# A change to a kernel

A Trainium2 kernel in Tile for eight cores. Each change is traced through the code before it is run; then its result is given, and at the end why.

## The inputs

From the reference program:

~~~python
D_MODEL = 1024
BATCH = 1
SEQ = 512
DEPTH = 1
PLE_DIM = 256
M_HEADS = 4
M_HEAD_DIM = 128
M_WIDTH = M_HEADS * M_HEAD_DIM
M_CONV = 4
M_CHUNK = 64
DA_HEADS = 4
DA_HEAD_DIM = 64
DA_V_DIM = 2 * DA_HEAD_DIM
DA_QK_WIDTH = DA_HEADS * 2 * DA_HEAD_DIM
DA_WIDTH = DA_HEADS * DA_V_DIM
Q_BLOCK = 128
REL_BUCKETS = 32
REL_MAX_DIST = 128
D_FF = 2816
FFN_CONV = 3
N_BRANCHES = 2
EPS = 1e-6
NEG_BIG = -1e30
SPLITS = (M_WIDTH, M_WIDTH, M_WIDTH, M_WIDTH, M_HEADS, M_HEADS,
          DA_QK_WIDTH, DA_QK_WIDTH, DA_WIDTH, N_BRANCHES * D_MODEL)
IN_COLS = sum(SPLITS)
kernel_name = "hybrid_mlstm_diffattn_convffn_block"
_first_inputs = setup_float32
~~~

The reference program's inputs, by name, type and shape, before any split over the cores:

~~~text
x: bfloat16 [1, 512, 1024]
p: bfloat16 [1, 1, 512, 256]
rel_bias: bfloat16 [32, 4]
norm_mix_g: bfloat16 [1, 1024]
w_in: bfloat16 [1, 1024, 5640]
b_if: bfloat16 [1, 8]
m_conv_w: bfloat16 [1, 4, 1024]
m_conv_b: bfloat16 [1, 1024]
m_norm_g: bfloat16 [1, 512]
da_lambda: bfloat16 [1, 4, 64]
da_norm_g: bfloat16 [1, 512]
w_br_m: bfloat16 [1, 512, 1024]
w_br_d: bfloat16 [1, 512, 1024]
w_out: bfloat16 [1, 1024, 1024]
norm_ffn_g: bfloat16 [1, 1024]
w_up: bfloat16 [1, 1024, 5632]
ffn_conv_w: bfloat16 [1, 3, 5632]
ffn_conv_b: bfloat16 [1, 5632]
w_down: bfloat16 [1, 2816, 1024]
norm_ple_g: bfloat16 [1, 1024]
w_ple_gate: bfloat16 [1, 1024, 1024]
w_ple: bfloat16 [1, 256, 1024]
norm_final_g: bfloat16 [1024]
~~~

## The kernel

This version passes the check below. Parts that the changes do not touch are left out, as marked.

~~~python
import math
import numpy as np
import concourse.bass as bass
from concourse import mybir
from concourse.kernels.custom_comms.operand import get_peer_info
from concourse.libnrt import ArmIdentity
from concourse.kernels.custom_comms import mesh
F32 = mybir.dt.float32
BF = mybir.dt.bfloat16
H = mybir.dt.float16
A = mybir.ActivationFunctionType
O = mybir.AluOpType
X = mybir.AxisListType.X
G8 = [list(range(8))]
EPS = 1e-6
YS = 0.125
AS = 0.0625
HS = 0.0625
def input_shard_spec():
    return {"p": (None, None, ("core_a", "core_b", "hbm"), None)}
def _buckets():
    n = np.arange(512)
    me = 16
    nf = np.maximum(n, 1).astype(np.float32)
    large = me + (np.log(nf / np.float32(me)) / np.float32(math.log(128 / me)) * np.float32(16)).astype(np.int32)
    large = np.minimum(large, 31)
    return np.where(n < me, n, large)
def kernel(tc, ins, outs):
    nc = tc.nc
    V, S, P, T, SY = nc.vector, nc.scalar, nc.gpsimd, nc.tensor, nc.sync
# ... lines 31 to 53 left out
    bscr = nc.dram_tensor("bscr", [128 * 640], BF, kind="Internal")
    from contextlib import ExitStack
    ctx = ExitStack()
    with ctx:
        sb = ctx.enter_context(tc.sbuf_pool(name="sb", bufs=1))
        sm = ctx.enter_context(tc.sbuf_pool(name="sm", bufs=1))
        def tl(shape, dt, name, tag=None):
            return sb.tile(shape, dt, name=name, tag=tag or name)
        def ld(dst, src):
            SY.dma_start(out=dst, in_=src)
# ... lines 64 to 71 left out
        onerow = tl([1, 512], H, "onerow")
# ... lines 73 to 78 left out
        kbf = tl([128, 128], BF, "kbf")
        w_in = ins["w_in"][0].rearrange("(k p) c -> p k c", p=128)
        wmix = tl([128, 8, 512], BF, "wmix")
        wg = tl([128, 8, 256], BF, "wg")
# ... lines 83 to 91 left out
        wbr = tl([128, 8, 1024], BF, "wbr")
        wo = tl([128, 8, 1024], BF, "wo")
        wu = tl([128, 8, 704], BF, "wu")
        wd = tl([128, 3, 1024], BF, "wd")
        wpg = tl([128, 8, 1024], BF, "wpg")
        wpl = tl([128, 2, 1024], BF, "wpl")
        hT = tl([128, 8, 512], H, "hT")
        sendY = tl([128, 8, 64], H, "sendY")
        recvY = tl([128, 8, 64], H, "recvY")
        sendG = tl([128, 8, 128], H, "sendG")
        recvG = tl([128, 8, 128], H, "recvG")
        idb = tl([8, 8], BF, "idb")
        gmix = tl([8, 128], BF, "gmix")
        gmixB = tl([128, 8, 128], BF, "gmixB")
        id16, sel16, idA = k16[:, 0:128], k16[:, 128:192], k16[:, 192:320]
        id32, blk32, tri32 = k32[:, 0:128], k32[:, 128:256], k32[:, 256:384]
        msk32 = k32[:, 384:512]
        idbf = kbf[:]
        w8 = tl([128, 8, 8], BF, "w8")
        b8 = tl([128, 8], BF, "b8")
        cwr = tl([8, 128], BF, "cwr")
        cbr = tl([1, 2, 128], BF, "cbr")
        gm = tl([128, 128], BF, "gm")
        bv = tl([128, 640], BF, "bv", "x1")
        BT = tl([128, 512], BF, "BT", "x1g")
        lv = tl([128, 4, 64], BF, "lv")
        gd = tl([128, 128], BF, "gd")
        rbB = tl([33, 128], BF, "rbB")
        wif = tl([128, 8, 2], BF, "wif")
        bif32 = tl([128, 2], F32, "bif32")
        cw = tl([128, 8], F32, "cw")
        dg = tl([128, 8, 128], H, "dg", "act")
        h4 = pid & 3
        off = h4 * 128 + ((pid >> 2) & 1) * 2056
        ET = mybir.EngineType
        tiny = tl([128, 1], F32, "tiny")
        S.activation(tiny[:], expo[:, 0:1], A.Ln, scale=-2.0)
        with tc.manual_schedule(engines={ET.SP}):
            ld(xt[:, 0, :], ins["x"][0, 0:128, :])
            ld(k16[:], c16d[:, :])
            ld(gmix[:], ins["norm_mix_g"][0].rearrange("(k p) -> k p", p=128))
            for i in range(1, 4):
                ld(xt[:, i, :], ins["x"][0, i * 128:(i + 1) * 128, :])
            ld(ohs[:], ohd[:, :])
            ld(rb[0:32, :], ins["rel_bias"][:, bass.ds(h4, 1)])
        def ldmix(j):
            ld(wmix[:, :, j * 128:(j + 1) * 128], w_in[:, :, bass.ds(off + j * 512, 128)])
        wo_d = ins["w_out"][0].rearrange("(k p) c -> p k c", p=128)
        def ldwo(b):
            ld(wo[:, b * 2:b * 2 + 2, :], wo_d[:, b * 2:b * 2 + 2, :])
        def ldrest():
            bigs = [lambda j=j: ld(wg[:, :, j * 128:(j + 1) * 128], w_in[:, :, bass.ds(pid * 128 + 3592 + j * 1024, 128)]) for j in range(2)]
            for b, nm in enumerate(("w_br_m", "w_br_d")):
                for q in range(2):
                    bigs.append(lambda b=b, nm=nm, q=q: ld(wbr[:, b * 4 + q * 2:b * 4 + q * 2 + 2, :], ins[nm][0].rearrange("(k p) c -> p k c", p=128)[:, q * 2:q * 2 + 2, :]))
            bigs += [lambda b=b: ldwo(b) for b in range(3)]
            smalls = []
# ... lines 149 to 162 left out
        def dummies(pw, n):
            for _ in range(n):
                T.matmul(pw[:], wz[:, 0:128], wz[:], start=True, stop=True)
        def phase1(sp, ps0, pv):
            pw = ps0.tile([128, 512], F32, name="pw")
            pb = [ps0.tile([128, 512], F32, name=f"pb{j}") for j in range(2)]
            sts, xns, pts = [], [], []
            for i in range(4):
                sts.append(sp.tile([128, 4], F32, name=f"st{i}"))
                xns.append(sp.tile([128, 1024], H, name=f"xn{i}"))
            def sq(i):
                junk = sp.tile([128, 1024], BF, name="junk")
                S.activation(junk[:], xt[:, i, :], A.Square, accum_out=sts[i][:, 0:1])
            def stat(i):
                st = sts[i]
                V.tensor_scalar(st[:, 1:2], st[:, 0:1], 1.0 / 1024, EPS, O.mult, O.add)
                P.tensor_tensor(st[:, 2:3], st[:, 1:2], expo[:, 0:1], O.pow)
            def xn(i):
                V.tensor_scalar(xns[i][:], xt[:, i, :], sts[i][:, 2:3], None, O.mult)
            def tr(i):
                pt = ps0.tile([128, 8, 128], H, name="pt", bufs=2)
                for k in range(8):
                    T.transpose(pt[:, k, :], xns[i][:, k * 128:(k + 1) * 128], id16)
                pts.append(pt)
            def ev(i):
                V.tensor_tensor(hT[:, :, i * 128:(i + 1) * 128], pts[i][:], gmixB[:], O.mult)
            for i in range(4):
                sq(i)
            V.tensor_copy(idb[:], id16[0:8, 0:8])
            dummies(pw, 5)
            pg = ps0.tile([128, 8], BF, name="pg")
            T.transpose(pg[:], gmix[:], idb[:])
            gmT = sp.tile([128, 8], BF, name="gmT")
            V.tensor_copy(gmT[:], pg[:])
            dummies(pw, 5)
            stat(0)
            V.tensor_copy(gmixB[:], gmT[:].unsqueeze(2).broadcast_to([128, 8, 128]))
            xn(0)
            tr(0)
# ... lines 202 to 206 left out
            ev(0)
            V.tensor_copy(rbB[:], rb[:].broadcast_to([33, 128]))
            T.matmul(pb[0][:], rbB[:], ohs[:, 0:512], start=True, stop=True)
            T.matmul(pb[1][:, 0:128], rbB[:], ohs[:, 512:640], start=True, stop=True)
            S.copy(bv[:, 0:512], pb[0][:])
            S.copy(bv[:, 512:640], pb[1][:, 0:128])
            stat(3)
            xn(2)
            tr(2)
            ev(1)
            vproj(pv, 0)
            pcw = ps0.tile([128, 8], BF, name="pcw", tag="pg")
            T.transpose(pcw[:], cwr[:], idb[:])
            S.copy(cw[:], pcw[:])
            for j in range(8):
                S.activation(dg[:, j, :], id16, A.Copy, scale=cw[:, j:j + 1])
            xn(3)
            tr(3)
            vproj(pv, 1)
            for j in range(2):
                V.tensor_copy(wif[:, :, j:j + 1], w8[:, :, bass.ds(h4 + 4 * j, 1)])
                V.tensor_copy(bif32[:, j:j + 1], b8[:, bass.ds(h4 + 4 * j, 1)])
            ev(2)
            vproj(pv, 2)
            ev(3)
        def vproj(pv, tt):
            for k in range(8):
                T.matmul(pv[:, tt, :], hT[:, k, tt * 128:(tt + 1) * 128], wmix[:, k, 256:384], start=k == 0, stop=k == 7)
        def gmm(pgt, b, s4):
            s = b * 4 + s4
            for k in range(8):
                T.matmul(pgt[0:64, s4, :], hT[:, k, s * 64:(s + 1) * 64], wg[:, k, 0:128], start=k == 0, stop=k == 7)
                T.matmul(pgt[64:128, s4, :], hT[:, k, s * 64:(s + 1) * 64], wg[:, k, 128:256], start=k == 0, stop=k == 7)
        def gact(sp, pgt, b, E):
            tg = sp.tile([128, 4, 128], F32, name="tg", bufs=2)
            S.activation(tg[:], pgt[:], A.Tanh, scale=0.5)
            E.tensor_scalar(sendG[:, b * 4:b * 4 + 4, :], tg[:], 1.0, 0.5, O.add, O.mult)
        def mlstm():
            with tc.tile_pool(name="psm", bufs=1, space=bass.MemoryType.PSUM) as ps, tc.sbuf_pool(name="spm", bufs=1) as sp:
                pq_ = lambda name, shape, dt=F32: ps.tile(shape, dt, name=name, tag="pq", bufs=2)
                small = lambda name, shape, dt=F32: ps.tile(shape, dt, name=name, tag="small")
                pv = gv
                pre = [sp.tile([128, 515], H, name=f"pre{j}") for j in range(2)]
                v1 = sp.tile([128, 4, 129], H, name="v1")
                lfp = sp.tile([128, 4], F32, name="lfp")
                dt_ = sp.tile([128, 1], F32, name="dt_")
                for j in range(2):
                    V.memset(pre[j][:, 0:3], 0.0)
                V.memset(v1[:, :, 128:129], 1.0)
                V.memset(lfp[:, 0:1], 0.0)
                def pifm(tts):
                    for tt in tts:
                        for k in range(8):
                            T.matmul(pif[:, tt, :], hT[:, k, tt * 128:(tt + 1) * 128], wif[:, k, :], start=k == 0, stop=k == 7)
# ... lines 261 to 263 left out
                z = sp.tile([128, 4], F32, name="z")
                V.tensor_scalar(z[:], pif[:, :, 1], bif32[:, 1:2], None, O.add)
                nz = sp.tile([128, 4], F32, name="nz")
                V.scalar_tensor_tensor(nz[:], z[:], -1.0, z[:], O.mult, O.min)
                az = sp.tile([128, 4], F32, name="az")
                P.tensor_tensor(az[:], ebase[:], nz[:], O.pow)
                S.activation(az[:], az[:], A.Ln, bias=1.0)
                iz = sp.tile([128, 4], F32, name="iz")
                V.tensor_scalar(iz[:], pif[:, :, 0], bif32[:, 0:1], None, O.add)
                S.activation(dt_[:], az[:, 0:1], A.Tanh)
                def proj(pq, j, ks):
                    for k in ks:
                        T.matmul(pq[:], wmix[:, k, j * 128:(j + 1) * 128], hT[:, k, :], start=k == 0, stop=k == 7)
# ... lines 277 to 279 left out
                lf = sp.tile([128, 4], F32, name="lf")
                V.scalar_tensor_tensor(lf[:], z[:], 0.0, az[:], O.min, O.subtract)
                V.tensor_copy(lfp[:, 1:2], lf[:, 0:1])
                V.tensor_tensor(lfp[:, 2:3], lf[:, 0:1], lf[:, 1:2], O.add)
                V.tensor_tensor(lfp[:, 3:4], lfp[:, 2:3], lf[:, 2:3], O.add)
                vproj(pv, 3)
                S.copy(v1[:, :, 0:128], pv[:])
                pq1 = pq_("pq1", [128, 512])
                proj(pq1, 1, range(2))
                pF = small("pF", [128, 4])
                T.matmul(pF[:], tri32, lf[:], start=True, stop=False)
                T.matmul(pF[:], ones32[:], lfp[:], start=False, stop=True)
                Fs = sp.tile([128, 4], F32, name="Fs")
                V.tensor_copy(Fs[:], pF[:])
                ng = sp.tile([128, 4], F32, name="ng")
# ... lines 295 to 299 left out
                nMr = sp.tile([1, 512], F32, name="nMr")
                V.tensor_tensor_scan(nMr[:], pgr[:], zrow[:], 0.0, O.min, O.min)
                g = sp.tile([128, 4], F32, name="g")
                V.tensor_scalar(g[:], ng[:], -1.0, None, O.mult)
                proj(pq1, 1, range(5, 8))
                S.copy(pre[1][:, 3:515], pq1[:])
                def conv(j):
                    pc = pq_("pc", [128, 512])
                    T.matmul(pc[:], cbr[:, j, :], onerow[:], start=True, stop=False)
                    for t in range(4):
                        T.matmul(pc[:], dg[:, j * 4 + t, :], pre[j][:, t:t + 512], start=False, stop=t == 3)
                    return pc
                def silu(j, pc):
                    th = sp.tile([128, 512], F32, name="th", bufs=2)
                    S.activation(th[:], pc[:], A.Tanh, scale=0.5)
                    q2 = sp.tile([128, 512], H, name=f"q2{j}")
                    V.scalar_tensor_tensor(q2[:], th[:], 1.0, pc[:], O.add, O.mult)
                    return q2
                pc0 = conv(0)
                pc1 = conv(1)
                pM = gv2[:].rearrange("p a b -> p (a b)")
                T.matmul(pM, ones32[0:1, :], nMr[:], start=True, stop=True)
                q2 = silu(0, pc0)
                k2 = silu(1, pc1)
                pMt = small("pMt", [128, 4])
                for tt in range(4):
                    T.transpose(pMt[:, tt:tt + 1], nMr[:, tt * 128:(tt + 1) * 128], id32[0:1, 0:1])
                Ds = [sp.tile([128, 512 - 128 * st], H, name=f"D{st}") for st in range(4)]
                nMd = sp.tile([128, 4, 128], F32, name="nMd")
                V.tensor_tensor(nMd[:], gv2[:], msk32.unsqueeze(1).broadcast_to([128, 4, 128]), O.add)
                def dexp(st):
                    if st < 3:
                        S.activation(Ds[st][:, 128:], pM[:, (st + 1) * 128:512], A.Exp, bias=g[:, st:st + 1])
                def dexpd(st):
                    S.activation(Ds[st][:, 0:128], nMd[:, st, :], A.Exp, bias=g[:, st:st + 1])
                dexp(0)
                dexpd(0)
                dexp(1)
                dexpd(1)
                dexp(2)
                dexpd(2)
                dexpd(3)
                em = sp.tile([128, 4], F32, name="em")
                V.tensor_tensor(em[:], pMt[:], Fs[:], O.subtract)
                S.activation(em[:], em[:], A.Exp, scale=2.0)
                cc = (1.0 / (0.5 * YS)) ** 2
                V.tensor_scalar(em[:], em[:], cc * EPS, None, O.mult)
                Ps = []
                def score(st):
                    L = 512 - 128 * st
                    pS = pq_("pS", [128, 512])
                    T.matmul(pS[:, 0:L], k2[:, st * 128:(st + 1) * 128], q2[:, st * 128:512], start=True, stop=True)
                    Pt = sp.tile([128, L], H, name=f"P{st}")
                    V.scalar_tensor_tensor(Pt[:], pS[:, 0:L], 128 ** -0.5 / 4, Ds[st][:], O.mult, O.mult)
                    Ps.append(Pt)
                po = ps.tile([128, 4, 128], F32, name="po", tag="md")
                def oproj(tt):
                    for k in range(8):
                        T.matmul(po[:, tt, :], hT[:, k, tt * 128:(tt + 1) * 128], wmix[:, k, 384:512], start=k == 0, stop=k == 7)
                num = [ps.tile([128, 2, 256], F32, name=f"num{j}", tag=f"num{j}") for j in range(2)]
                rs = sp.tile([128, 4], F32, name="rs")
                dn = sp.tile([128, 4], F32, name="dn")
                ss = sp.tile([128, 4], F32, name="ss")
                dd = sp.tile([128, 4], F32, name="dd")
                def nums(j):
                    for tt in (2 * j, 2 * j + 1):
                        for st in range(tt + 1):
                            T.matmul(num[j][:, tt - 2 * j, 0:129], Ps[st][:, (tt - st) * 128:(tt - st + 1) * 128], v1[:, st, :], start=st == 0, stop=st == tt)
                    for tt in (2 * j, 2 * j + 1):
                        jq = sp.tile([128, 128], F32, name="jq", bufs=2)
                        S.activation(jq[:], num[j][:, tt - 2 * j, 0:128], A.Square, accum_out=ss[:, tt:tt + 1])
                    c = slice(2 * j, 2 * j + 2)
                    V.tensor_scalar(dd[:, c], num[j][:, :, 128], cc * EPS, None, O.mult)
                    V.tensor_tensor(dn[:, c], num[j][:, :, 128], dd[:, c], O.mult)
                    V.tensor_tensor(dn[:, c], dn[:, c], em[:, c], O.max)
                    V.scalar_tensor_tensor(ss[:, c], ss[:, c], cc / 128, dn[:, c], O.mult, O.add)
                    P.tensor_tensor(rs[:, c], ss[:, c], expo[:, c], O.pow)
                score(0)
                oproj(0)
                score(1)
                oproj(1)
                score(2)
                oproj(2)
                score(3)
                nums(0)
                oproj(3)
                tho = sp.tile([128, 4, 128], F32, name="tho")
                S.activation(tho[:], po[:], A.Tanh, scale=0.5)
                nums(1)
                sgo = sp.tile([128, 4, 128], H, name="sgo")
                V.scalar_tensor_tensor(sgo[:], tho[:], 1.0, gm[:].unsqueeze(1).broadcast_to([128, 4, 128]), O.add, O.mult)
                for s4 in range(4):
                    gmm(gv, 0, s4)
                gmm(gv2, 1, 0)
                py = small("py", [128, 512], H)
                for tt in range(4):
                    y = sp.tile([128, 128], H, name="y", bufs=4)
                    V.scalar_tensor_tensor(y[:], num[tt // 2][:, tt % 2, 0:128], rs[:, tt:tt + 1], sgo[:, tt, :], O.mult, O.mult)
                    if tt == 2:
                        gmm(gv2, 1, 1)
                    T.transpose(py[:, tt * 128:(tt + 1) * 128], y[:], id16)
                gact(sp, gv, 0, P)
                V.tensor_copy(sendY[:], py[:].rearrange("p (s r) -> p s r", s=8))
                gmm(gv2, 1, 2)
                gmm(gv2, 1, 3)
        def diffattn():
            with tc.tile_pool(name="psd", bufs=1, space=bass.MemoryType.PSUM) as ps, tc.sbuf_pool(name="spd", bufs=1) as sp:
                lam = sp.tile([128, 1], F32, name="lam")
                pv = gv
                dl = sp.tile([128, 1], F32, name="dl")
                S.activation(dl[:], expo[:, 0:1], A.Exp)
                dv = sp.tile([128, 4, 128], H, name="dv")
                qT = sp.tile([128, 512], H, name="qT")
                kT = sp.tile([128, 512], H, name="kT")
                for j in range(2):
                    pq = ps.tile([128, 512], F32, name="pqd", tag=f"s{j+1}", bufs=2)
# ... lines 416 to 425 left out
                lp = sp.tile([128, 2, 64], F32, name="lp")
                lvv = lv[:].rearrange("p (a b) d -> p a b d", b=2)
                V.tensor_tensor(lp[:], lvv[:, :, 0, :], lvv[:, :, 1, :], O.mult)
                ls = sp.tile([128, 2], F32, name="ls")
# ... lines 430 to 433 left out
                def sbias(tt):
                    L = 128 * (tt + 1)
                    p12 = []
                    for j in range(2):
                        pS = ps.tile([128, 512], F32, name=f"pS{j}", tag=f"s{j+1}", bufs=2)
                        T.matmul(pS[:, 0:L], id16, BT[:, 512 - L:512], start=True, stop=False)
                        p12.append(pS)
                    return p12
                def smm(tt, p12=None):
                    L = 128 * (tt + 1)
                    p12 = p12 or sbias(tt)
                    for j in range(2):
                        T.matmul(p12[j][:, 0:L], qT[j * 64:j * 64 + 64, tt * 128:(tt + 1) * 128], kT[j * 64:j * 64 + 64, 0:L], start=False, stop=True)
                    return p12
                def smax(tt, p12):
                    L = 128 * (tt + 1)
                    nm = sp.tile([128, 2], F32, name="nm", bufs=4)
                    l12 = sp.tile([128, 2], F32, name="l12", bufs=4)
                    es = []
                    for j in range(2):
                        V.tensor_reduce(nm[:, j:j + 1], p12[j][:, 0:L], X, O.max, negate=True)
                        e = sp.tile([128, 512], H, name=f"e{j}", bufs=4)
                        S.activation(e[:, 0:L], p12[j][:, 0:L], A.Exp, bias=nm[:, j:j + 1], accum_out=l12[:, j:j + 1])
                        es.append(e)
                    return es, l12
                def diag(l12):
                    r12 = sp.tile([128, 2], F32, name="r12", bufs=4)
                    V.reciprocal(r12[:], l12[:])
                    dd = sp.tile([128, 2, 128], H, name="dd", bufs=2)
                    V.tensor_scalar(dd[:, 0, :], id16, r12[:, 0:1], None, O.mult)
                    V.tensor_scalar(dd[:, 1, :], id16, r12[:, 1:2], lam[:], O.mult, O.mult)
                    return dd
                def probT(tt, es, dd):
                    pa = ps.tile([128, 512], F32, name="pa", tag="pa")
                    for st in range(tt + 1):
                        c = slice(st * 128, (st + 1) * 128)
                        for j in range(2):
                            T.matmul(pa[:, c], es[j][:, c], dd[:, j, :], start=j == 0, stop=j == 1)
                    return pa
                pos = ps.tile([128, 4, 128], F32, name="pos")
                def evT(tt, pa):
                    L = 128 * (tt + 1)
                    aT = sp.tile([128, 512], H, name="aT", bufs=2)
                    V.tensor_copy(aT[:, 0:L], pa[:, 0:L])
                    return aT
                def av(tt, aT):
                    po = pos[:, tt, :]
                    for st in range(tt + 1):
                        T.matmul(po, aT[:, st * 128:(st + 1) * 128], dv[:, st, :], start=st == 0, stop=st == tt)
                    return po
                def ssq(po):
                    jk = sp.tile([128, 128], F32, name="jk", bufs=2)
                    ss = sp.tile([128, 2], F32, name="ssd", bufs=4)
                    S.activation(jk[:], po, A.Square, accum_out=ss[:, 0:1])
                    return ss
                def srs(ss):
                    V.tensor_scalar(ss[:, 0:1], ss[:, 0:1], cc / 128, cc * EPS, O.mult, O.add)
                    P.tensor_tensor(ss[:, 1:2], ss[:, 0:1], expo[:, 0:1], O.pow)
                def fin_y(po, ss):
                    y = sp.tile([128, 128], H, name="yd", bufs=4)
                    V.scalar_tensor_tensor(y[:], po, ss[:, 1:2], gd[:], O.mult, O.mult)
                    return y
                p3 = smm(3)
                p2 = smm(2)
                e3, l3 = smax(3, p3)
                e2, l2 = smax(2, p2)
                gmm(gv, 0, 0)
                gmm(gv, 0, 1)
                gmm(gv, 0, 2)
                d3 = diag(l3)
                p1 = smm(1)
                pa3 = probT(3, e3, d3)
                e1, l1 = smax(1, p1)
                a3 = evT(3, pa3)
                p0 = smm(0)
                d2 = diag(l2)
                gmm(gv, 0, 3)
                o3 = av(3, a3)
                pa2 = probT(2, e2, d2)
                gact(sp, gv, 0, P)
                e0, l0 = smax(0, p0)
                ss3 = ssq(o3)
                a2 = evT(2, pa2)
                d1 = diag(l1)
                srs(ss3)
                gmm(gv2, 1, 0)
                o2 = av(2, a2)
                pa1 = probT(1, e1, d1)
                ss2 = ssq(o2)
                a1 = evT(1, pa1)
                d0 = diag(l0)
                srs(ss2)
                y3 = fin_y(o3, ss3)
                gmm(gv2, 1, 1)
                o1 = av(1, a1)
                pa0 = probT(0, e0, d0)
                ss1 = ssq(o1)
                a0 = evT(0, pa0)
                srs(ss1)
                y2 = fin_y(o2, ss2)
                o0 = av(0, a0)
                gmm(gv2, 1, 2)
                ss0 = ssq(o0)
                srs(ss0)
                y1 = fin_y(o1, ss1)
                y0 = fin_y(o0, ss0)
                py = ps.tile([128, 512], H, name="pyy", tag="s1", bufs=2)
                for tt, y in ((3, y3), (2, y2), (1, y1), (0, y0)):
                    T.transpose(py[:, tt * 128:(tt + 1) * 128], y[:], id16)
                V.tensor_copy(sendY[:], py[:].rearrange("p (s r) -> p s r", s=8))
                gmm(gv2, 1, 3)
        order = {ET.SP, ET.PE, ET.DVE, ET.Activation}
        psg = ctx.enter_context(tc.tile_pool(name="psg", bufs=1, space=bass.MemoryType.PSUM))
        gv = psg.tile([128, 4, 128], F32, name="gv", tag="gv")
        gv2 = psg.tile([128, 4, 128], F32, name="gv2", tag="gv2")
        with tc.tile_pool(name="ps0", bufs=1, space=bass.MemoryType.PSUM) as ps0, tc.sbuf_pool(name="sp0", bufs=1) as sp0:
            with tc.manual_schedule(engines=order):
                ldmix(2)
                for jj in range(2):
                    ld(cwr[jj * 4:jj * 4 + 4, :], ins["m_conv_w"][0][:, bass.ds(h4 * 128 + 512 * jj, 128)])
                ld(w8[:], w_in[:, :, 2048:2056])
                ld(b8[:], ins["b_if"][0:1, :].broadcast_to([128, 8]))
                ldmix(0)
                for jj in range(2):
                    ld(cbr[:, jj, :], ins["m_conv_b"][0:1, bass.ds(h4 * 128 + 512 * jj, 128)])
                phase1(sp0, ps0, gv)
                ld(bscr[:].rearrange("(p f) -> p f", p=128), bv[:])
                ldmix(1)
                ld(k32[:], c32d[:, :])
                ld(BT[:], bass.AP(bscr, 127, [[639, 128], [1, 512]]))
                ldmix(3)
                ld(lv[:], ins["da_lambda"][0:1].broadcast_to([128, 4, 64]))
                ld(kbf[:], cbd[:, :])
                ld(gd[:], ins["da_norm_g"][0:1, bass.ds(h4 * 128, 128)].broadcast_to([128, 128]))
                ld(gm[:], ins["m_norm_g"][0:1, bass.ds(h4 * 128, 128)].broadcast_to([128, 128]))
                ldrest()
        side = [ArmIdentity(k, n=128).logical % 8 >= 4 for k in range(128)]
        alike, span = [], {0}
        for x in range(1, 128):
            if x not in span and all(side[k] == side[k ^ x] for k in range(128)):
                alike.append(x)
                span |= {y ^ x for y in span}
        order1 = {ET.PE, ET.DVE, ET.Activation}
        for arm in tc.SwitchCoreId([ET.SP, ET.PE, ET.DVE, ET.Activation, ET.Pool], n=128, alike=alike):
            with tc.manual_schedule(engines=order1):
                if side[arm]:
                    diffattn()
                else:
                    mlstm()
        with tc.manual_schedule(engines=order1):
            gact(sm, gv2, 1, V)
        with tc.collective(replica_groups=G8, shared_outs=[recvY[:], recvG[:]], sems=2) as cc_:
            for c, (rv, sd) in enumerate(((recvY, sendY), (recvG, sendG))):
                cc_.remote_dma_broadcast_einops(rv[:], sd[:], remote_sem=cc_.sems[c], rearrange="R P S F -> S P R F")
            for c, rv in enumerate((recvY, recvG)):
                cc_.wait_inc(cc_.sems[c], 16, acquire=[rv[:]])
        ps2_ = ctx.enter_context(tc.tile_pool(name="ps2", bufs=1, space=bass.MemoryType.PSUM))
        class ps2:
            @staticmethod
            def tile(shape, dt, name, tag=None, bufs=None):
                if tag in ("small", "pw2"):
                    return psg.tile(shape, dt, name=name, tag={"small": "gv", "pw2": "gv2"}[tag])
                return ps2_.tile(shape, dt, name=name, tag=tag, **({"bufs": bufs} if bufs else {}))
        pw2 = ps2.tile([128, 512], F32, name="pw2", tag="pw2")
        def warm(n, rhs):
            for _ in range(n):
                T.matmul(pw2[:], wz[:, 0:128], rhs, start=True, stop=True)
        big = lambda name, w=512: ps2.tile([128, w], F32, name=name, tag="big", bufs=5)
        dgl = tl([128, 1], F32, "dgl")
        S.activation(dgl[:], recvY[:, 0, 0:1], A.Gelu_apprx_tanh)
        order3 = {ET.PE, ET.DVE, ET.Activation}
        mt = [(0, 128), (128, 128), (256, 96), (352, 128), (480, 128), (608, 96)]
        fcw = tl([128, 6, 4], F32, "fcw")
# ... lines 607 to 609 left out
        gr = tl([128, 512], F32, "gr")
        ir1 = sm.tile([128, 1], F32, name="ir1")
        with tc.manual_schedule(engines=order3):
            pfc = ps2.tile([128, 6, 4], BF, name="pfc", tag="small")
            for i, (c0, cn) in enumerate(mt):
                T.transpose(pfc[0:cn, i, :], fcr[:, c0:c0 + cn], idb[0:4, 0:4])
            ppT = ps2.tile([128, 2, 64], BF, name="ppT", tag="tr")
            for k in range(2):
# ... lines 618 to 620 left out
            for i in (3, 0, 4, 1, 5, 2):
                cn = mt[i][1]
                if i < 3:
                    V.tensor_scalar(fcw[0:cn, i, :], pfc[0:cn, i, :], AS, None, O.mult)
                else:
                    V.tensor_copy(fcw[0:cn, i, :], pfc[0:cn, i, :])
            for t in range(3):
                V.tensor_scalar(dgv[0:96, t, :], id16[0:96, :], fcw[0:96, 2, t:t + 1], None, O.mult)
            V.tensor_copy(wo[0:1, 6, 0:1], recvG[0:1, 0, 0:1])
            V.tensor_copy(wu[0:1, 0:1, 0:1], recvG[0:1, 0:1, 0:1])
        w_up = ins["w_up"][0].rearrange("(k p) c -> p k c", p=128)
        wdn = ins["w_down"][0]
        with tc.manual_schedule(engines={mybir.EngineType.SP}):
            ldwo(3)
            for kq in range(2):
                for j in range(2):
                    ld(wu[:, kq * 4:kq * 4 + 4, j * 352:(j + 1) * 352], w_up[:, kq * 4:kq * 4 + 4, bass.ds(pid * 352 + 2816 * j, 352)])
        prod = tl([128, 1024], H, "prod")
        mxT = tl([128, 8, 64], H, "mxT")
        pmx = [ps2.tile([128, 4, 64], F32, name=f"pmx{i}", tag=("tr", "small")[i]) for i in range(2)]
        x1 = tl([128, 512], F32, "x1")
        x1g = tl([128, 512], F32, "x1g")
        st1 = sm.tile([128, 4], F32, name="st1")
# ... lines 644 to 648 left out
        jk = sm.tile([128, 256], F32, name="jkr", bufs=2)
        hv = lambda t: [t[:, 0:256], t[:, 256:512]]
        def rstd(st, halves, shadow):
            pst = ps2.tile([128, 1], F32, name="pst", tag="small")
            for c in range(2):
                S.activation(jk[:], halves[c], A.Square, accum_out=st[:, c:c + 1])
                T.matmul(pst[:], blk32, st[:, c:c + 1], start=c == 0, stop=c == 1)
            shadow()
            V.tensor_scalar(st[:, 2:3], pst[:], 1.0 / 1024, EPS, O.mult, O.add)
            P.tensor_tensor(st[:, 3:4], st[:, 2:3], expo[:, 0:1], O.pow)
            return st[:, 3:4]
        with tc.manual_schedule(engines=order3):
# ... lines 661 to 684 left out
            ph2 = [ps2.tile([128, 256], H, name=f"ph2{c}", tag=("tr", "small")[c]) for c in range(2)]
# ... lines 686 to 696 left out
        with tc.collective(replica_groups=G8, shared_outs=[recv2[0][:], recv2[1][:]], sems=2) as cc_:
            for c in range(2):
                cc_.remote_dma_broadcast_einops(recv2[c][:], send2[c][:], remote_sem=cc_.sems[c], repeat="R p f -> S p R f")
            for c in range(2):
                cc_.wait_inc(cc_.sems[c], 16, acquire=[recv2[c][:]])
        act = tl([128, 3, 512], H, "act")
        V.tensor_copy(gple[0:1, 0:1], recv2[1][0:1, 0, 0:1])
        V.tensor_copy(wpg[0:1, 0:1, 0:1], recv2[1][0:1, 0:1, 0:1])
        with tc.manual_schedule(engines={mybir.EngineType.SP}):
# ... lines 706 to 715 left out
        def upk(pu, part, i, ks):
            cn = mt[i][1]
            c0 = part * 352 + mt[i][0]
            for kk in ks:
                j, h = kk // 2, kk % 2
                T.matmul(pu[0:cn, :], wu[:, h * 4 + j, c0:c0 + cn], recv2[j // 2][:, :, (j % 2) * 128 + h * 64:(j % 2) * 128 + h * 64 + 64], start=kk == 0, stop=kk == 7)
        def up(part, i):
            pu = big("pu")
            upk(pu, part, i, range(8))
            return pu
        def convdve(pu, mi, cn):
            yg = sm.tile([128, 512], F32, name="yg", bufs=3)
            S.activation(yg[0:cn, :], pu[0:cn, :], A.Identity, scale=fcw[0:cn, mi, 2:3], bias=fcw[0:cn, mi, 3:4])
            V.scalar_tensor_tensor(yg[0:cn, 1:512], pu[0:cn, 0:511], fcw[0:cn, mi, 1:2], yg[0:cn, 1:512], O.mult, O.add)
            V.scalar_tensor_tensor(yg[0:cn, 2:512], pu[0:cn, 0:510], fcw[0:cn, mi, 0:1], yg[0:cn, 2:512], O.mult, O.add)
            return yg
        send3 = [tl([128, 8, 256], H, f"send3{c}", "wmix" if c == 0 else "wg") for c in range(2)]
        recv3 = [tl([128, 8, 256], H, f"recv3{c}", "xt" if c == 0 else None) for c in range(2)]
        def down(pd, s, c, i):
            cn = mt[i][1]
            for h in range(2):
                o = h * 512 + c * 256
                T.matmul(pd[h * 64:(h + 1) * 64, :], act[0:cn, i, s * 64:(s + 1) * 64], wd[0:cn, i, o:o + 256], start=i == 0, stop=i == 2)
        def dstore(pd, s, c):
            if s % 2:
                V.tensor_copy(send3[c][:, s, :], pd[:])
            else:
                S.copy(send3[c][:, s, :], pd[:])
        vp = sm.tile([128, 514], H, name="vp")
        V.memset(vp[:, 0:2], 0.0)
        with tc.manual_schedule(engines={ET.PE}):
# ... lines 747 to 750 left out
            for i in range(3):
# ... lines 752 to 754 left out
                gel = sm.tile([128, 512], H, name="gel", bufs=2)
# ... lines 756 to 771 left out
            for q in range(2):
                pvc = ps2.tile([128, 256], F32, name=f"pvc{q}", tag=("tr", "small")[q])
# ... lines 774 to 785 left out
        with tc.collective(replica_groups=G8, shared_outs=[recv3[0][:], recv3[1][:]], sems=2) as cc_:
            for c in range(2):
                cc_.remote_dma_broadcast_einops(recv3[c][:], send3[c][:], remote_sem=cc_.sems[c], rearrange="R P S F -> S P R F")
            for c in range(2):
                cc_.wait_inc(cc_.sems[c], 16, acquire=[recv3[c][:]])
        hg = tl([128, 512], H, "hg", "h2")
        hgT = tl([128, 512], H, "hgT")
        base = tl([128, 512], F32, "base")
        st2 = sm.tile([128, 4], F32, name="st2")
        sc2 = sm.tile([128, 1], F32, name="sc2")
# ... lines 796 to 798 left out
        st3 = sm.tile([128, 4], F32, name="st3")
        fin = tl([128, 512], BF, "fin")
        with tc.manual_schedule(engines=order3):
# ... lines 802 to 805 left out
            phg = [ps2.tile([128, 256], H, name=f"phg{c}", tag=("tr", "pw2")[c]) for c in range(2)]
            pst = ps2.tile([128, 1], F32, name="pst2", tag="small")
            pz2 = [big("pz2", 256) for _ in range(2)]
            def plemm(c, j0):
                for jj in (j0, j0 + 1):
                    for kh in range(2):
                        for h in range(2):
                            o = h * 512 + c * 256
                            T.matmul(pz2[c][h * 64:(h + 1) * 64, :], hgT[:, jj * 128 + kh * 64:jj * 128 + kh * 64 + 64], wpg[:, kh * 4 + jj, o:o + 256], start=jj == 0 and kh == 0, stop=jj == 3 and kh == 1)
            def sum2(c):
                for r in range(8):
                    T.matmul(px2[c][:], idA, recv3[c][:, r, :], start=False, stop=r == 7)
                V.tensor_tensor(hv(hg)[c], px2[c][:], hv(gr)[c], O.mult)
                S.activation(jk[:], px2[c][:], A.Square, accum_out=st2[:, c:c + 1])
            def hgt(c):
                for j in range(2):
                    T.transpose(phg[c][:, j * 128:(j + 1) * 128], hg[:, (2 * c + j) * 128:(2 * c + j + 1) * 128], id16)
                V.tensor_copy(hv(hgT)[c], phg[c][:])
                V.tensor_tensor(hv(base)[c], px2[c][:], hv(pwh)[c], O.add)
            def psum2(c):
                T.matmul(pst[:], blk32, st2[:, c:c + 1], start=c == 0, stop=c == 1)
# ... lines 827 to 854 left out
        with tc.collective(replica_groups=G8, shared_outs=[near[:], far[:]], sems=2) as cc_:
            for arm in tc.SwitchCoreId([ET.Pool], n=128):
# ... lines 857 to 861 left out
                else:
                    cc_.wait_entry_barrier(synchronizes=[near[:], far[:]])
                    for g, buf in enumerate((near, far)):
                        total = sum(bin(get_peer_info(place[arm.logical + q], arm.pa).peer_dma_mask).count("1") for q in range(max(1, g * 4), g * 4 + 4))
                        cc_.wait_inc(cc_.sems[g], total, acquire=[buf[:]])
        ov = outs[0][0].rearrange("(R r) (h c) -> h r R c", r=64, h=2)
        with tc.If(pid == 0):
# ... lines 869 to 875 left out
~~~

## The check

Each version is built for the chip and then run in the instruction-level simulator with its race detector on. The run must end, and the outputs must be finite and agree with the reference within bounds. A version can fail by a data race, a semaphore race, a deadlock, NaN or inf, wrong values, a read of memory that it has not written, or a refusal by the build. The simulator fills memory that was never written with NaN and refuses most reads of bytes that still belong to an earlier tile. Tile gives a tile its slot at its first write; tiles of one tag take their slots in the order in which the code first writes them, while other ready work may be reordered; a deadlock over slots is found when the kernel is built.

## Change 1, to the kernel above

~~~diff
--- before.py
+++ after.py
@@ -100,7 +100,7 @@
         recvY = tl([128, 8, 64], H, "recvY")
         sendG = tl([128, 8, 128], H, "sendG")
         recvG = tl([128, 8, 128], H, "recvG")
-        idb = tl([8, 8], BF, "idb")
+        idb = tl([10, 10], BF, "idb")
         gmix = tl([8, 128], BF, "gmix")
         gmixB = tl([128, 8, 128], BF, "gmixB")
         id16, sel16, idA = k16[:, 0:128], k16[:, 128:192], k16[:, 192:320]
@@ -109,8 +109,7 @@
         idbf = kbf[:]
         w8 = tl([128, 8, 8], BF, "w8")
         b8 = tl([128, 8], BF, "b8")
-        cwr = tl([8, 128], BF, "cwr")
-        cbr = tl([1, 2, 128], BF, "cbr")
+        cwr = tl([10, 128], BF, "cwr")
         gm = tl([128, 128], BF, "gm")
         bv = tl([128, 640], BF, "bv", "x1")
         BT = tl([128, 512], BF, "BT", "x1g")
@@ -119,7 +118,8 @@
         rbB = tl([33, 128], BF, "rbB")
         wif = tl([128, 8, 2], BF, "wif")
         bif32 = tl([128, 2], F32, "bif32")
-        cw = tl([128, 8], F32, "cw")
+        cw = tl([128, 10], F32, "cw")
+        cbh = tl([128, 2], F32, "cbh")
         dg = tl([128, 8, 128], H, "dg", "act")
         h4 = pid & 3
         off = h4 * 128 + ((pid >> 2) & 1) * 2056
@@ -188,10 +188,10 @@
                 V.tensor_tensor(hT[:, :, i * 128:(i + 1) * 128], pts[i][:], gmixB[:], O.mult)
             for i in range(4):
                 sq(i)
-            V.tensor_copy(idb[:], id16[0:8, 0:8])
+            V.tensor_copy(idb[:], id16[0:10, 0:10])
             dummies(pw, 5)
-            pg = ps0.tile([128, 8], BF, name="pg")
-            T.transpose(pg[:], gmix[:], idb[:])
+            pg = ps0.tile([128, 8], BF, name="pg", tag="pcw")
+            T.transpose(pg[:], gmix[:], idb[0:8, 0:8])
             gmT = sp.tile([128, 8], BF, name="gmT")
             V.tensor_copy(gmT[:], pg[:])
             dummies(pw, 5)
@@ -215,7 +215,7 @@
             tr(2)
             ev(1)
             vproj(pv, 0)
-            pcw = ps0.tile([128, 8], BF, name="pcw", tag="pg")
+            pcw = ps0.tile([128, 10], BF, name="pcw", tag="pcw")
             T.transpose(pcw[:], cwr[:], idb[:])
             S.copy(cw[:], pcw[:])
             for j in range(8):
@@ -226,6 +226,7 @@
             for j in range(2):
                 V.tensor_copy(wif[:, :, j:j + 1], w8[:, :, bass.ds(h4 + 4 * j, 1)])
                 V.tensor_copy(bif32[:, j:j + 1], b8[:, bass.ds(h4 + 4 * j, 1)])
+            V.tensor_scalar(cbh[:], cw[:, 8:10], 0.5, None, O.mult)
             ev(2)
             vproj(pv, 2)
             ev(3)
@@ -305,15 +306,16 @@
                 S.copy(pre[1][:, 3:515], pq1[:])
                 def conv(j):
                     pc = pq_("pc", [128, 512])
-                    T.matmul(pc[:], cbr[:, j, :], onerow[:], start=True, stop=False)
                     for t in range(4):
-                        T.matmul(pc[:], dg[:, j * 4 + t, :], pre[j][:, t:t + 512], start=False, stop=t == 3)
+                        T.matmul(pc[:], dg[:, j * 4 + t, :], pre[j][:, t:t + 512], start=t == 0, stop=t == 3)
                     return pc
                 def silu(j, pc):
                     th = sp.tile([128, 512], F32, name="th", bufs=2)
-                    S.activation(th[:], pc[:], A.Tanh, scale=0.5)
+                    S.activation(th[:], pc[:], A.Tanh, scale=0.5, bias=cbh[:, j:j + 1])
+                    pcb = sp.tile([128, 512], F32, name="pcb", bufs=2)
+                    V.tensor_scalar(pcb[:], pc[:], cw[:, 8 + j:9 + j], None, O.add)
                     q2 = sp.tile([128, 512], H, name=f"q2{j}")
-                    V.scalar_tensor_tensor(q2[:], th[:], 1.0, pc[:], O.add, O.mult)
+                    V.scalar_tensor_tensor(q2[:], th[:], 1.0, pcb[:], O.add, O.mult)
                     return q2
                 pc0 = conv(0)
                 pc1 = conv(1)
@@ -325,25 +327,13 @@
                 for tt in range(4):
                     T.transpose(pMt[:, tt:tt + 1], nMr[:, tt * 128:(tt + 1) * 128], id32[0:1, 0:1])
                 Ds = [sp.tile([128, 512 - 128 * st], H, name=f"D{st}") for st in range(4)]
-                nMd = sp.tile([128, 4, 128], F32, name="nMd")
-                V.tensor_tensor(nMd[:], gv2[:], msk32.unsqueeze(1).broadcast_to([128, 4, 128]), O.add)
-                def dexp(st):
-                    if st < 3:
-                        S.activation(Ds[st][:, 128:], pM[:, (st + 1) * 128:512], A.Exp, bias=g[:, st:st + 1])
-                def dexpd(st):
-                    S.activation(Ds[st][:, 0:128], nMd[:, st, :], A.Exp, bias=g[:, st:st + 1])
-                dexp(0)
-                dexpd(0)
-                dexp(1)
-                dexpd(1)
-                dexp(2)
-                dexpd(2)
-                dexpd(3)
+                for st in range(4):
+                    S.activation(Ds[st][:], pM[:, st * 128:512], A.Exp, bias=g[:, st:st + 1])
+                    P.affine_select(Ds[st][:, 0:128], Ds[st][:, 0:128], [[1, 128]], O.is_ge, 0.0, base=0, channel_multiplier=-1)
                 em = sp.tile([128, 4], F32, name="em")
                 V.tensor_tensor(em[:], pMt[:], Fs[:], O.subtract)
                 S.activation(em[:], em[:], A.Exp, scale=2.0)
                 cc = (1.0 / (0.5 * YS)) ** 2
-                V.tensor_scalar(em[:], em[:], cc * EPS, None, O.mult)
                 Ps = []
                 def score(st):
                     L = 512 - 128 * st
@@ -374,22 +364,25 @@
                     V.tensor_tensor(dn[:, c], dn[:, c], em[:, c], O.max)
                     V.scalar_tensor_tensor(ss[:, c], ss[:, c], cc / 128, dn[:, c], O.mult, O.add)
                     P.tensor_tensor(rs[:, c], ss[:, c], expo[:, c], O.pow)
+                oproj(0)
+                oproj(1)
                 score(0)
-                oproj(0)
                 score(1)
-                oproj(1)
+                oproj(2)
                 score(2)
-                oproj(2)
+                oproj(3)
                 score(3)
+                V.tensor_scalar(em[:], em[:], cc * EPS, None, O.mult)
+                gmm(gv, 0, 0)
                 nums(0)
-                oproj(3)
+                gmm(gv, 0, 1)
                 tho = sp.tile([128, 4, 128], F32, name="tho")
                 S.activation(tho[:], po[:], A.Tanh, scale=0.5)
                 nums(1)
                 sgo = sp.tile([128, 4, 128], H, name="sgo")
                 V.scalar_tensor_tensor(sgo[:], tho[:], 1.0, gm[:].unsqueeze(1).broadcast_to([128, 4, 128]), O.add, O.mult)
-                for s4 in range(4):
-                    gmm(gv, 0, s4)
+                gmm(gv, 0, 2)
+                gmm(gv, 0, 3)
                 gmm(gv2, 1, 0)
                 py = small("py", [128, 512], H)
                 for tt in range(4):
@@ -470,14 +463,13 @@
                         for j in range(2):
                             T.matmul(pa[:, c], es[j][:, c], dd[:, j, :], start=j == 0, stop=j == 1)
                     return pa
-                pos = ps.tile([128, 4, 128], F32, name="pos")
                 def evT(tt, pa):
                     L = 128 * (tt + 1)
                     aT = sp.tile([128, 512], H, name="aT", bufs=2)
                     V.tensor_copy(aT[:, 0:L], pa[:, 0:L])
                     return aT
                 def av(tt, aT):
-                    po = pos[:, tt, :]
+                    po = ps.tile([128, 128], F32, name=f"po{tt}", tag="pos" if tt in (0, 3) else "s2", bufs=1 if tt in (0, 3) else 2)[:]
                     for st in range(tt + 1):
                         T.matmul(po, aT[:, st * 128:(st + 1) * 128], dv[:, st, :], start=st == 0, stop=st == tt)
                     return po
@@ -498,8 +490,6 @@
                 e3, l3 = smax(3, p3)
                 e2, l2 = smax(2, p2)
                 gmm(gv, 0, 0)
-                gmm(gv, 0, 1)
-                gmm(gv, 0, 2)
                 d3 = diag(l3)
                 p1 = smm(1)
                 pa3 = probT(3, e3, d3)
@@ -507,16 +497,15 @@
                 a3 = evT(3, pa3)
                 p0 = smm(0)
                 d2 = diag(l2)
-                gmm(gv, 0, 3)
+                gmm(gv, 0, 1)
                 o3 = av(3, a3)
                 pa2 = probT(2, e2, d2)
-                gact(sp, gv, 0, P)
                 e0, l0 = smax(0, p0)
                 ss3 = ssq(o3)
                 a2 = evT(2, pa2)
                 d1 = diag(l1)
                 srs(ss3)
-                gmm(gv2, 1, 0)
+                gmm(gv, 0, 2)
                 o2 = av(2, a2)
                 pa1 = probT(1, e1, d1)
                 ss2 = ssq(o2)
@@ -524,21 +513,24 @@
                 d0 = diag(l0)
                 srs(ss2)
                 y3 = fin_y(o3, ss3)
-                gmm(gv2, 1, 1)
+                pa0 = probT(0, e0, d0)
                 o1 = av(1, a1)
-                pa0 = probT(0, e0, d0)
+                gmm(gv, 0, 3)
                 ss1 = ssq(o1)
                 a0 = evT(0, pa0)
                 srs(ss1)
                 y2 = fin_y(o2, ss2)
                 o0 = av(0, a0)
-                gmm(gv2, 1, 2)
+                gmm(gv2, 1, 0)
                 ss0 = ssq(o0)
+                gact(sp, gv, 0, P)
                 srs(ss0)
                 y1 = fin_y(o1, ss1)
                 y0 = fin_y(o0, ss0)
                 py = ps.tile([128, 512], H, name="pyy", tag="s1", bufs=2)
                 for tt, y in ((3, y3), (2, y2), (1, y1), (0, y0)):
+                    if tt in (0, 1):
+                        gmm(gv2, 1, 2 - tt)
                     T.transpose(py[:, tt * 128:(tt + 1) * 128], y[:], id16)
                 V.tensor_copy(sendY[:], py[:].rearrange("p (s r) -> p s r", s=8))
                 gmm(gv2, 1, 3)
@@ -551,11 +543,10 @@
                 ldmix(2)
                 for jj in range(2):
                     ld(cwr[jj * 4:jj * 4 + 4, :], ins["m_conv_w"][0][:, bass.ds(h4 * 128 + 512 * jj, 128)])
+                    ld(cwr[8 + jj:9 + jj, :], ins["m_conv_b"][0:1, bass.ds(h4 * 128 + 512 * jj, 128)])
                 ld(w8[:], w_in[:, :, 2048:2056])
                 ld(b8[:], ins["b_if"][0:1, :].broadcast_to([128, 8]))
                 ldmix(0)
-                for jj in range(2):
-                    ld(cbr[:, jj, :], ins["m_conv_b"][0:1, bass.ds(h4 * 128 + 512 * jj, 128)])
                 phase1(sp0, ps0, gv)
                 ld(bscr[:].rearrange("(p f) -> p f", p=128), bv[:])
                 ldmix(1)
@@ -580,13 +571,6 @@
                     diffattn()
                 else:
                     mlstm()
-        with tc.manual_schedule(engines=order1):
-            gact(sm, gv2, 1, V)
-        with tc.collective(replica_groups=G8, shared_outs=[recvY[:], recvG[:]], sems=2) as cc_:
-            for c, (rv, sd) in enumerate(((recvY, sendY), (recvG, sendG))):
-                cc_.remote_dma_broadcast_einops(rv[:], sd[:], remote_sem=cc_.sems[c], rearrange="R P S F -> S P R F")
-            for c, rv in enumerate((recvY, recvG)):
-                cc_.wait_inc(cc_.sems[c], 16, acquire=[rv[:]])
         ps2_ = ctx.enter_context(tc.tile_pool(name="ps2", bufs=1, space=bass.MemoryType.PSUM))
         class ps2:
             @staticmethod
@@ -599,8 +583,6 @@
             for _ in range(n):
                 T.matmul(pw2[:], wz[:, 0:128], rhs, start=True, stop=True)
         big = lambda name, w=512: ps2.tile([128, w], F32, name=name, tag="big", bufs=5)
-        dgl = tl([128, 1], F32, "dgl")
-        S.activation(dgl[:], recvY[:, 0, 0:1], A.Gelu_apprx_tanh)
         order3 = {ET.PE, ET.DVE, ET.Activation}
         mt = [(0, 128), (128, 128), (256, 96), (352, 128), (480, 128), (608, 96)]
         fcw = tl([128, 6, 4], F32, "fcw")
@@ -610,6 +592,7 @@
         gr = tl([128, 512], F32, "gr")
         ir1 = sm.tile([128, 1], F32, name="ir1")
         with tc.manual_schedule(engines=order3):
+            gact(sm, gv2, 1, V)
             pfc = ps2.tile([128, 6, 4], BF, name="pfc", tag="small")
             for i, (c0, cn) in enumerate(mt):
                 T.transpose(pfc[0:cn, i, :], fcr[:, c0:c0 + cn], idb[0:4, 0:4])
@@ -626,8 +609,15 @@
                     V.tensor_copy(fcw[0:cn, i, :], pfc[0:cn, i, :])
             for t in range(3):
                 V.tensor_scalar(dgv[0:96, t, :], id16[0:96, :], fcw[0:96, 2, t:t + 1], None, O.mult)
-            V.tensor_copy(wo[0:1, 6, 0:1], recvG[0:1, 0, 0:1])
-            V.tensor_copy(wu[0:1, 0:1, 0:1], recvG[0:1, 0:1, 0:1])
+        with tc.collective(replica_groups=G8, shared_outs=[recvY[:], recvG[:]], sems=2) as cc_:
+            for c, (rv, sd) in enumerate(((recvY, sendY), (recvG, sendG))):
+                cc_.remote_dma_broadcast_einops(rv[:], sd[:], remote_sem=cc_.sems[c], rearrange="R P S F -> S P R F")
+            for c, rv in enumerate((recvY, recvG)):
+                cc_.wait_inc(cc_.sems[c], 16, acquire=[rv[:]])
+        dgl = tl([128, 1], F32, "dgl")
+        S.activation(dgl[:], recvY[:, 0, 0:1], A.Gelu_apprx_tanh)
+        V.tensor_copy(wo[0:1, 6, 0:1], recvG[0:1, 0, 0:1])
+        V.tensor_copy(wu[0:1, 0:1, 0:1], recvG[0:1, 0:1, 0:1])
         w_up = ins["w_up"][0].rearrange("(k p) c -> p k c", p=128)
         wdn = ins["w_down"][0]
         with tc.manual_schedule(engines={mybir.EngineType.SP}):
~~~

### Trace

1. The hunks in order.
- `idb` becomes [10,10].
- `cwr` becomes [10,128]; `cbr` goes; `cw` becomes [128,10]; `cbh` [128,2] is new.
- `pg` and `pcw` share PSUM tag "pcw"; `pcw` is [128,10].
- A DVE op writes `cbh` in phase1.
- `conv` loses its bias matmul, so tap 0 starts the group; `silu` takes the bias from `cbh` and `cw[:, 8 + j:9 + j]` through a new `pcb`.
- `nMd` goes; Exp covers the whole row, then Pool `affine_select` zeroes a triangle.
- The `em` scaling moves; `oproj`, `score` and `gmm` are reordered.
- `pos` is split into `po{tt}` on tags "pos" and "s2"; diffattn's `gmm`, `pa0` and `gact` move.
- Bias loads go to `cwr` rows 8 and 9.
- The second `gact`, the first collective, `dgl` and two marker copies move later.

2. Transposes. `cwr` rows 0:4 and 4:8 come from `m_conv_w`; rows 8:9 and 9:10 from two [1,128] loads for jj = 0, 1. All ten rows are written before `T.transpose(pcw[:], cwr[:], idb[:])`. In is [10,128], identity [10,10], out [128,10], all BF. The Trainium skill's PSUM page says that 2-byte transposes write slots in pairs; ten is even with unit step, so each element lands at its own address. `gmix` has 8 rows and uses `idb[0:8, 0:8]`. The later `idb[0:4, 0:4]` is inside the larger tile and still an identity.

3. ps0 banks: pw 1, pb0 and pb1 2, pt 2, tag "pcw" 1, plus gv and gv2: 8. `pcw` takes the slot of `pg` once `V.tensor_copy(gmT[:], pg[:])` has read it, which stands far earlier on DVE. Lines 202 to 206 of phase1 are left out.

4. `cbh`. Could its place on DVE block? It waits for `S.copy(cw[:], pcw[:])`, which needs the transpose issued after `vproj(pv, 0)`, which needs `ev(0)`, earlier on DVE. PE has `tr(3)` after the transpose, needing `xn(3)`, which is before `cbh`. The chain runs forward only. On SP the bias loads precede everything that waits on phase1.

5. Conv arithmetic. With `start=t == 0`, t = 0 clears and overwrites all 512 columns, t = 1, 2 add, and t = 3 stops. `pre[j][:, 0:3]` is memset and 3:515 copied. The ScalarE form is func(scale·in + bias): tanh(0.5·pc + 0.5·b). `pcb` is pc + b, and q2 = (th + 1)·pcb. For j = 0 the bias is column 8, for j = 1 column 9, matching the loads. This equals the former result. `pcb` has one PSUM input and a [P,1] fp32 scalar. The remaining use of `cbr` in printed lines is nil.

6. Space: `pcb` adds 2 × 2 KiB per partition, `nMd` gives back 2 KiB and `cbr` 512 B. Growth is under 2 KiB in the mLSTM arm; the total cannot be formed from printed lines.

7. Mask. Pattern [[1,128]], base 0, channel multiplier -1 gives t - p ≥ 0. Partition p is the key s and the column is the query t, so causal elements stay and the rest become 0.0. For st = 0 `Ds[0]` is 512 wide from `pM[:, 0:512]`; for st = 3 it is 128 wide from `pM[:, 384:512]`. The off-diagonal part has t > s. Operands are SBUF, so Pool may touch them. `score` multiplies by `Ds[st][:]` after the Pool write, and Tile orders ACT, Pool and DVE over that tile.

8. Could the unmasked Exp overflow fp16 for t < s? `nMr` is a running minimum starting at 0, so the exponent is g_s - M_t with M_t ≥ 0, and it can be positive for t < s. Above about 11.1 the fp16 result is inf. The size depends on forget gates, whose drawn biases are not shown. If inf arises, it sits only in the triangle that is replaced by 0.0, as a selection and not a product; no other instruction reads `Ds` first. It cannot become inf·0. A check on intermediate values could still object; that remains open.

9. mLSTM order. The pq ring of 2 goes on with pc0, pc1, pS0 to pS3. pS0 needs both readers of pc0 (tanh, `pcb`), neither of which waits for PE work after score(0). pS2 needs pS0's DVE read. `oproj(0)` to `oproj(3)` fill `po` columns in turn, all before `tho`. `gmm(gv, 0, 0)` overwrites gv after `S.copy(v1[:, :, 0:128], pv[:])`; Tile's dependency covers that. The four `gmm(gv, 0, s4)` calls precede `gact`. Scaling of `em` follows its Exp and precedes `nums(0)`, its reader. Banks: pq 2, small 1, md 1, num 2, gv, gv2: 8.

10. diffattn ring "s2", two slots A, B: pqd1 A, p3 B, p2 A, p1 B, p0 A, po2 B, po1 A. po2 needs `smax(1, p1)` done; it is earlier on DVE and ACT. po1 needs `smax(0, p0)`, likewise earlier, and p0 is on PE before. "pos": po3, then po0, which needs `ssq(o3)` and y3 = `fin_y(o3, ss3)`; y3 stands before `o0` and needs only ACT, DVE and Pool work already issued. Banks: s1 2, s2 2, pa 1, pos 1, gv, gv2: 8.

11. `pa0` moved ahead of `o1`: tag "pa" has one slot, so it waits for `evT(1, pa1)`, earlier on DVE, and for `d0`, also earlier. `o1` needs `a1`, and its slot as in step 10. No cycle. Each po is now a tile of its own; of the four only po0 takes the bank of another po, that of po3 (step 10). `pyy` on s1 takes the slot of p1[0], read in `smax(1, p1)`.

12. Gates in diffattn: gv gets s4 = 0, 1, 2, 3 before `gact(sp, gv, 0, P)`. gv2 gets 0, then tt = 1 gives 2-1 = 1, tt = 0 gives 2, then 3. All slices are written once. In `gmm` the two interleaved groups write partitions 0:64 and 64:128, separate quadrants, so one start does not clear the other's bits.

13. Moved collective. `gact(sm, gv2, 1, V)` writes `sendG[:, 4:8]` before the collective in code, and reads gv2 before any printed first write of `pw2`, which takes that slot; `pfc` takes gv, whose last readers are in the arms. Waits removed with the block reappear: both `wait_inc(cc_.sems[c], 16, ...)` precede the reads by `dgl` and the marker copies. Semaphores and increments are unchanged. The markers write `wo[0:1, 6, 0:1]` and `wu[0:1, 0:1, 0:1]` before `ldwo(3)` and the wu loads, which overwrite them. Lines 607 to 609 and 618 to 620 are left out.

14. Weighing: bank counts are 8 in each pool phase, slot chains run forward, and the algebra is the same. The riskiest new access is the unmasked Exp into `Ds`, closed for the outputs by `P.affine_select(Ds[st][:, 0:128], ...)` before `score`; a transient inf is the leading alternative. The forecast is that it passes.

Verdict before the run: it passes the check (chance of passing: 71 in 100).

### Result

The version produced NaN or inf.

~~~text
concourse.bass_interp.WorkerFailure: Worker process crashed during simulation: 1 (exit code 1), 2 (exit code 1), 3 (exit code 1), 4 (exit code 1)
Worker 1 raised bass_rust.NonfiniteError: D0_840 has 4245 nonfinite elements, 25.909423828125%
(The other workers' errors are in this exception's `raised`, and on stderr.)
~~~

## Trying a fix

Step 8 found it and left it open: in `D0_840`, 4245 elements are 25.909% of 16384, the 128 by 128 block that `P.affine_select` reads, so inf stood there before selection. The exponent needs a bound before each of the four `A.Exp` calls; selecting later cannot supply it.

~~~diff
--- before.py
+++ after.py
@@ -329,5 +329,7 @@
                 Ds = [sp.tile([128, 512 - 128 * st], H, name=f"D{st}") for st in range(4)]
                 for st in range(4):
-                    S.activation(Ds[st][:], pM[:, st * 128:512], A.Exp, bias=g[:, st:st + 1])
+                    dm = sp.tile([128, 512], F32, name="dm", tag="pcb", bufs=2)
+                    V.tensor_scalar(dm[:, 0:512 - 128 * st], pM[:, st * 128:512], g[:, st:st + 1], 0.0, O.add, O.min)
+                    S.activation(Ds[st][:], dm[:, 0:512 - 128 * st], A.Exp)
                     P.affine_select(Ds[st][:, 0:128], Ds[st][:, 0:128], [[1, 128]], O.is_ge, 0.0, base=0, channel_multiplier=-1)
                 em = sp.tile([128, 4], F32, name="em")
~~~

An exponent held at or below 0 gives at most 1, so `Ds` stays finite. For causal elements the running minimum in `nMr` already keeps it there, apart from rounding, so their values stand; `affine_select` still zeroes the rest. `dm` shares the two `pcb` slots and adds no space; its third and fourth writes wait for earlier Exps, which need no later DVE work. What remains is a second fault in the reordered gates or collective that the crash hid; passing is likely. Chance of passing: 85 in 100.

The patched version passed the check.

The run confirms that bounded exponents let the whole check pass; it does not prove each reordered hunk by itself, and the patched version was not run on a chip. The patch cures the fault and keeps `P.affine_select`. It gives up Exp straight from PSUM: DVE now first copies all 1280 columns of the four rows, though only the first 128 of each need the bound, which is the narrower place to mend.

## Why change 1 failed

Under this check, Exp must get an exponent that its output dtype can hold, also where the result is later replaced, if the replacing instruction reads it. `nMr` gives that bound for t ≥ s only; for t < s, `g` rises as log forget gates accumulate. Before the change the `msk32` add into `nMd` lowered those exponents first.

On a chip the select would write 0.0 over those elements before `score` reads them, so as far as the printed code shows only the checker objects (not run).

The trace in hindsight. Step 8 found the place but did not settle it. It wrote "no other instruction reads `Ds` first" and left the check on intermediates open. Yet `P.affine_select(Ds[st][:, 0:128], Ds[st][:, 0:128], ...)` itself reads the inf, and the check lists NaN or inf as a failure apart from wrong values.

The size was left unestimated because the biases are not shown. An estimate was available: staying below 11.09 across 127 steps needs a mean log forget gate smaller than 0.0873 in magnitude, ignoring input gates, while a gate near one half gives 0.69. Step 14 then weighed harmlessness to the outputs as if it were the check.

Step 6 holds on recount: `pcb` 4 KiB less `nMd` 2 KiB and `cbr` 512 B is 1.5 KiB. The slot chains of steps 9 and 10 hold as well. The patched version passed with these parts in place, and no second fault showed.

To carry over. When a causal mask moves from before an Exp to after it, bound the exponent on the masked side against the output dtype's largest value (about 11.09 for fp16). A later select does not hide an inf from a check that inspects operands on the way.
